# A change to a kernel

A Trainium2 kernel in Tile. Each change is traced through the code before it is run; then its result is given, and at the end why.

## The inputs

From the reference program:

~~~python
D_MODEL = 2048
BATCH = 1
SEQ = 256
DEPTH = 1
CHUNK = 64
EPS = 1e-6
MIX_WIDTH = D_MODEL
SSD_HEAD_DIM = 64
SSD_INNER = MIX_WIDTH // 2
SSD_HEADS = SSD_INNER // SSD_HEAD_DIM
SSD_GROUPS = 2
SSD_STATE = 128
SSD_CONV = 4
SSD_CONV_DIM = SSD_INNER + 2 * SSD_GROUPS * SSD_STATE
FOX_HEAD_DIM = 64
FOX_INNER = MIX_WIDTH - SSD_INNER
FOX_HEADS = FOX_INNER // FOX_HEAD_DIM
Q_BLOCK = 128
PEER_HEADS = 8
PEER_N_KEYS = 128
PEER_N_EXPERTS = PEER_N_KEYS * PEER_N_KEYS
PEER_KEY_DIM = 256
PEER_TOPK = 16
PEER_TOKEN_BLOCK = 128
IN_SPLITS = (SSD_INNER, SSD_CONV_DIM, SSD_HEADS, FOX_INNER, FOX_INNER, FOX_INNER, FOX_HEADS)
IN_PROJ_DIM = sum(IN_SPLITS)
N_MEM = 256
HEAD_DIM = 128
N_ATTN_HEADS = 8
ATTN_WIDTH = N_ATTN_HEADS * HEAD_DIM
CONV_CH = D_MODEL // 2
MIX_WIDTH_2 = ATTN_WIDTH + CONV_CH
IN_WIDTH = 3 * ATTN_WIDTH + 2 * CONV_CH
CONV_K = 31
MOBA_BLOCK = 256
MOBA_TOPK = 3
Q_CHUNK = 64
N_BUCKETS = 32
MAX_DISTANCE = 2048
N_CROSS_HEADS = 4
CROSS_HEAD_DIM = 128
def setup_inputs(seed=0):
    out = dict(first_inputs(seed))
    for name, value in second_inputs(seed + 1).items():
        if name != "x":
            out[name + "_2"] = value
    return out
def setup_inputs(seed=0):
    import zlib
    import numpy as np
    out = dict(_drawn_inputs(seed))
    spreads = {}
    factors = {'g_mix_2': 5.426,
     'conv_b_2': 3.152,
     'conv_ln_g_2': 5.822,
     'conv_ln_b_2': 6.466,
     'g_cross_2': 8.0,
     'g_mem_2': 8.0,
     'g_mlp_2': 9.465,
     'g_final_2': 7.911}
    for name, (base, spread) in spreads.items():
        noise = np.random.default_rng([zlib.crc32(name.encode()), seed]).standard_normal(out[name].shape)
        drawn = base * np.exp(spread * noise) if base else spread * noise
        out[name] = __import__('jax').numpy.asarray(drawn.astype(out[name].dtype))
    for name, factor in factors.items():
        out[name] = (out[name] * factor).astype(out[name].dtype)
    return out
~~~

## The kernel

This version passes the check below. Parts that the changes do not touch are left out, as marked.

~~~python
import math
from collections import deque
from contextlib import ExitStack
import numpy as np
import concourse.bass as bass
from concourse import mybir
F32 = mybir.dt.float32
F32R = mybir.dt.float32r
F16 = mybir.dt.float16
U32 = mybir.dt.uint32
AF = mybir.ActivationFunctionType
OP = mybir.AluOpType
AX = mybir.AxisListType
PSUM = bass.MemoryType.PSUM
DRAM = bass.MemoryType.DRAM
P = 128
T = 256
D = 2048
KD = D // P
EPS = 1e-6
NEG = -1e30
GSCALE = 2.0 ** 15
RATES = (2, 4, 1, 1.2, 1, 2, 2, 2, 3, 6, 6, 6)
VEC = {}
_o = 0
for _n, _w in (
    ("ln1", 16), ("ln2", 16), ("lnf", 16), ("g_mix", 16), ("g_cross", 16), ("g_mem", 16),
    ("g_mlp", 16), ("ssd_norm", 8), ("conv_w", 48), ("conv_b", 12), ("conv_w2", 248),
    ("conv_b2", 8), ("ln_g2", 8), ("ln_b2", 8), ("dtf_b", 32), ("a_log", 16), ("d_skip", 16),
):
    VEC[_n] = (_o, _o + _w)
    _o += _w
NVEC = _o
CON = {}
_o = 0
for _n, _w in (
    ("ident", 128), ("tri", 128), ("ones", 128), ("mask_qk", 256), ("mask_kq", 128),
    ("iota", 128),
):
    CON[_n] = (_o, _o + _w)
    _o += _w
NCON = _o
def build(tc, A, out):
    nc = tc.nc
    mm = nc.tensor.matmul
    es = ExitStack()
    with es:
        const = es.enter_context(tc.tile_pool(name="const", bufs=1))
        main = es.enter_context(tc.tile_pool(name="main", bufs=1))
        wp = es.enter_context(tc.tile_pool(name="wstream", bufs=3))
        ps = es.enter_context(tc.tile_pool(name="psum", bufs=2, space=PSUM))
        dram = es.enter_context(tc.tile_pool(name="dram", bufs=1, space=DRAM))
        lanes = [deque(), deque()]
        turn = [0]
        def later(gen, lane=0):
            lanes[lane].append(gen)
        credit = [0.0]
        def step(n=1):
            if n > 0:
                credit[0] += n
                n = int(credit[0])
                credit[0] -= n
            while n and (lanes[0] or lanes[1]):
                turn[0] ^= 1
                lane = lanes[turn[0]]
                if lane:
                    if next(lane[0], lanes) is lanes:
                        lane.popleft()
                    else:
                        n -= 1
        soon = deque()
        def flush(n=1):
            while n and soon:
                if next(soon[0], soon) is soon:
                    soon.popleft()
                else:
                    n -= 1
        def drain():
            flush(-1)
            step(-1)
        def load_w(src, kt=4, n=512):
            raw = wp.tile([P, 4, 512], F32, name="raw", bufs=3)
            nc.sync.dma_start(raw[:, :kt, :n], src)
            return raw
        def split_w(raw, k0, kt=2, n=512):
            hi = wp.tile([P, 2, 512], F32R, name="whi", bufs=3)
            lo = wp.tile([P, 2, 512], F32R, name="wlo", bufs=3)
            nc.scalar.copy(hi[:, :kt, :n], raw[:, k0 : k0 + kt, :n])
            nc.vector.tensor_sub(
                lo[:, :kt, :n], raw[:, k0 : k0 + kt, :n], hi[:, :kt, :n].bitcast(F32)
            )
            return hi, lo
        def gemm_block(xh, xl, ks, src, evac, rate=2):
            acc = [ps.tile([P, 512], F32, name="acc%d" % t) for t in range(2)]
            n = len(ks)
            for g in range(0, n, 4):
                raw = load_w(src(g // 4))
                for k0 in range(0, 4, 2):
                    hi, lo = split_w(raw, k0)
                    for k in range(2):
                        kk = ks[g + k0 + k]
                        first = g + k0 + k == 0
                        last = g + k0 + k == n - 1
                        for t in range(2):
                            tsl = slice(t * P, t * P + P)
                            mm(acc[t], xh[:, kk, tsl], hi[:, k], start=first, stop=False)
                            mm(acc[t], xh[:, kk, tsl], lo[:, k], start=False, stop=False)
                            mm(acc[t], xl[:, kk, tsl], hi[:, k], start=False, stop=last)
                    flush()
                step(rate)
            after = evac(acc)
            if after is not None:
                next(after)
                soon.append(after)
        def new_hT():
            h = main.tile([P, KD, T], F32R, name="hTh", tag="hTh", bufs=2)
            l = main.tile([P, KD, T], F32R, name="hTl", tag="hTl", bufs=2)
            return h, l
        def scratch(shape, tag):
            return main.tile(shape, F32, name="scr", tag=tag, bufs=2)
        def tp_tile():
            return ps.tile([P, 512], F32, name="tp")
        def mm_tile():
            return ps.tile([P, 512], F32, name="mm")
        def tpose(src, ncols=2):
            tp = tp_tile().rearrange("p (c t) -> p c t", c=2)
            for c in range(ncols):
                for t in range(2):
                    nc.tensor.transpose(tp[:, c, t * P : t * P + P], src(c, t), ident)
            return tp
        def split_x(h, l, c0, tp, n=2, g=None):
            if g is None:
                nc.scalar.copy(h[:, c0 : c0 + n], tp[:, :n])
                nc.vector.tensor_sub(l[:, c0 : c0 + n], tp[:, :n], h[:, c0 : c0 + n].bitcast(F32))
                return
            for c in range(n):
                s = g[:, c0 + c : c0 + c + 1]
                nc.scalar.activation(h[:, c0 + c], tp[:, c], AF.Copy, scale=s)
                nc.vector.scalar_tensor_tensor(
                    l[:, c0 + c], tp[:, c], s, h[:, c0 + c].bitcast(F32), OP.mult, OP.subtract
                )
        def transpose_block(h, l, x, nb, g):
            for c2 in range(0, 4, 2):
                c = nb * 4 + c2
                tp = tpose(lambda j, t: x[:, t, (c + j) * P : (c + j + 1) * P])
                split_x(h, l, c, tp, g=g)
                yield
        def rstd_of(ss, n, name, extra=None):
            tot = main.tile([P, 2], F32, name="rtot", bufs=2)
            nc.vector.tensor_reduce(tot, ss, AX.X, OP.add)
            if extra is not None:
                nc.vector.tensor_mul(tot, tot, extra)
            nc.scalar.activation(tot, tot, AF.Sqrt, bias=epsc, scale=1.0 / n)
            r = main.tile([P, 2], F32, name=name, bufs=1)
            nc.vector.reciprocal(r, tot)
            return r
        def sq_sum(x, acc_col, n=512):
            junk = main.tile([P, 512], F16, name="junk", bufs=1)
            nc.scalar.activation(junk[:, :n], x, AF.Square, accum_out=acc_col)
        con = const.tile([P, NCON], F32)
        vec = const.tile([P, NVEC], F32)
        nc.sync.dma_start(vec, A["vecs"])
        C = {n: con[:, a:b] for n, (a, b) in CON.items()}
        V = {n: vec[:, a:b] for n, (a, b) in VEC.items()}
        ident = C["ident"]
        epsc = const.tile([P, 1], F32)
        nc.vector.memset(epsc, EPS)
        env = dict(locals())
        front(env)
        peer(env)
        second(env)
def phase_pool(tc, name, right=False):
    kw = {"side": "right" if tc.default_side == "left" else "left"} if right else {}
    return tc.tile_pool(name=name, bufs=1, reuse_waits="tile", **kw)
class NS:
    def __init__(self, d):
        self.__dict__.update(d)
def bc(ap, shape):
    return ap.to_broadcast(shape)
def front(env):
    z = NS(env)
    nc, ps, main, wp, A, tc, mm = z.nc, z.ps, z.main, z.wp, z.A, z.tc, z.mm
    V, C, ident = z.V, z.C, z.ident
    es2 = ExitStack()
    fp = es2.enter_context(phase_pool(tc, "fox", True))
    with phase_pool(tc, "ssd", True) as sp:
        xh, xl = z.new_hT()
        xT = z.scratch([P, KD, T], "hTh")
        def load_x(g):
            gs = slice(4 * g, 4 * g + 4)
            nc.sync.dma_start(xT[:, gs], A["xT"][:, gs])
            for k in range(4 * g, 4 * g + 4):
                s = V["ln1"][:, k : k + 1]
                nc.scalar.activation(xh[:, k], xT[:, k], AF.Copy, scale=s)
                nc.vector.scalar_tensor_tensor(
                    xl[:, k], xT[:, k], s, xh[:, k].bitcast(F32), OP.mult, OP.subtract
                )
        def src(nb):
            return lambda g: A["w_in"][nb, g]
        def src0(g):
            load_x(g)
            return A["w_in"][0, g]
        pre0 = []
        def evac0(acc):
            nc.sync.dma_start(z.con, A["cons"])
            for t in range(2):
                xr = z.load_w(A["x"][:, t].rearrange("p (a b) -> p a b", b=512))
                for b in range(4):
                    z.sq_sum(xr[:, b], ss[:, t, b : b + 1])
            pre0.extend(acc)
        ss = main.tile([P, 2, 4], F32, name="ss", bufs=2)
        z.gemm_block(xh, xl, range(16), src0, evac0)
        r = z.rstd_of(ss, D, "rstd1")
        r8 = main.tile([P, 2], F32, name="rstd1q")
        nc.vector.tensor_scalar_mul(r8, r, 0.125)
        mh, ml = z.new_hT()
        wdt = z.load_w(A["w_in_s"], 1)
        cat = fp.tile([P, 2, 32], F32)
        dt = sp.tile([P, 2, 16], F32)
        acc = z.mm_tile()
        for k0 in range(0, 16, 8):
            wh = wp.tile([P, 2, 512], F32R, name="whi", bufs=3)
            wl = wp.tile([P, 2, 512], F32R, name="wlo", bufs=3)
# ... lines 224 to 234 left out
        dT = sp.tile([32, T], F32)
# ... lines 236 to 243 left out
        cum = fp.tile([P, 2, 32], F32)
        cumT = fp.tile([P, 384], F32R)
        sel = fp.tile([P, 32], F32R)
        ea = sp.tile([P, 16], F32)
        def decays():
            cat2 = cat.rearrange("p a b -> p (a b)")
            e = sp.tile([P, 64], F32)
            s = sp.tile([P, 64], F32)
            s2 = sp.tile([P, 64], F32)
            pl = sp.tile([P, 64], F32)
# ... lines 254 to 270 left out
            Ae = sp.tile([P, 16], F32)
# ... lines 272 to 284 left out
            cat0 = sp.tile([P, 32], F32)
# ... lines 286 to 305 left out
        cv = sp.tile([P, 12, T], F32)
# ... lines 307 to 324 left out
        def evac_xbc(nb):
            def f(acc):
                sb = fp.tile([P, 2, 512], F32, name="pre", bufs=2)
                for t in range(2):
                    nc.scalar.activation(sb[:, t], acc[t], AF.Copy, scale=r[:, t : t + 1])
                z.later(conv(nb, sb))
            return f
# ... lines 332 to 335 left out
        sz = sp.tile([P, 2, 1024], F32)
        def evac_z(nb):
            def f(acc):
                for t in range(2):
                    nc.scalar.activation(
                        sz[:, t, nb * 512 : nb * 512 + 512], acc[t], AF.Silu, scale=r[:, t : t + 1]
                    )
            return f
        for nb in range(2):
            z.gemm_block(xh, xl, range(16), src(3 + nb), evac_z(nb))
        def ssd():
            xs = sp.tile([P, 2, 1024], F32)
            xdt = sp.tile([P, 2, 1024], F32)
# ... lines 349 to 361 left out
            Bt = sp.tile([P, 2, P], F32)
# ... lines 363 to 366 left out
            cb = sp.tile([P, 2, 2, P], F32)
# ... lines 368 to 374 left out
            ssg = sp.tile([P, 2, 2], F32)
            yield
            for g in range(2):
                gs = slice(g * 512, g * 512 + 512)
                py = [z.mm_tile() for t in range(2)]
                st = sp.tile([P, 512], F32, name="st", bufs=1)
                for hq in range(2):
                    L = sp.tile([P, 4, 2, P], F32, name="L", bufs=2)
# ... lines 383 to 399 left out
                    xd = sp.tile([P, 4, 64], F32, name="xd", bufs=2)
# ... lines 401 to 423 left out
                for t in range(2):
# ... lines 425 to 431 left out
                    if t:
                        yo = sp.tile([P, 8, 64], F32, name="yo")
# ... lines 434 to 442 left out
            rg = sp.tile([P, 2, 2], F32)
# ... lines 444 to 454 left out
        def tposed(o, sb):
            for c2 in range(0, 4, 2):
                tp = z.tpose(lambda j, t: sb[:, t, (c2 + j) * P : (c2 + j + 1) * P])
                nc.scalar.copy(o[:, c2 : c2 + 2], tp)
                yield
        env["tposed"] = tposed
        def qkv(half, pool):
            sb = {}
            def evac(n):
                def f(acc):
                    if n == "v":
                        sb[n] = pool.tile([P, 2, 512], F32, name="v_f")
                    else:
                        sb[n] = fp.tile([P, 2, 512], F32, name="pre", bufs=2)
# ... lines 469 to 473 left out
                    if n != "v":
                        sb[n] = pool.tile([P, 4, T], F32, name=n + "T")
# ... lines 476 to 480 left out
        def heads(half, qT, kT, v):
            def first(i):
# ... lines 483 to 490 left out
                yield softmax_causal(
                    z, fp, sc,
                    lambda t: (cum[:, t, 16 + h : 17 + h], OP.add, C["mask_qk"][:, P * (1 - t) :]),
                )
            def second(i, s):
                pr, j = divmod(i, 2)
                hp = slice(j * 64, j * 64 + 64)
                pt = transposed(z, fp, s)
                yield
                po = attend(z, pt, v, slice(pr * P, pr * P + P))
                c = 8 + half * 4 + pr
                nc.scalar.copy(mh[hp, c], po[hp, :T])
                nc.vector.tensor_sub(ml[hp, c], po[hp, :T], mh[hp, c].bitcast(F32))
                yield
            return two_by_two(8, first, second)
        args = qkv(0, fp)
        z.drain()
    xp = z.es.enter_context(tc.tile_pool(name="xp", bufs=1))
    x = xp.tile([P, 2, D], F32, name="x")
# ... lines 510 to 516 left out
    def res(nb, ss=None, to=None, g=None):
        sl = slice(nb * 512, nb * 512 + 512)
        def f(acc):
            for t in range(2):
                nc.vector.tensor_add(x[:, t, sl], acc[t], x[:, t, sl])
                if ss is not None:
                    z.sq_sum(x[:, t, sl], ss[:, t, nb : nb + 1])
            yield
            if to is not None:
                yield from z.transpose_block(*to, x, nb, g)
        return f
# ... lines 528 to 531 left out
    ss2 = main.tile([P, 2, 4], F32, name="ss", bufs=2)
# ... lines 533 to 538 left out
def two_by_two(n, first, second):
    prev = None
    for i in range(n + 1):
        s = None
        if i < n:
            for s in first(i):
                yield
        if i:
            yield from second(i - 1, prev)
        prev = s
def softmax_causal(z, pool, sc, bias):
    nc = z.nc
    s = pool.tile([P, 384], F32, name="s_att", bufs=3)
    mx = pool.tile([P, 2], F32, name="mx_att", bufs=2)
    sm = pool.tile([P, 2], F32, name="sm_att", bufs=2)
# ... lines 554 to 564 left out
def transposed(z, pool, s):
    tp = z.tp_tile()
    for j in range(3):
        z.nc.tensor.transpose(tp[:, j * P : j * P + P], s[:, j * P : j * P + P], z.ident)
    pt = pool.tile([P, 384], F32, name="pt_att", bufs=2)
    z.nc.scalar.copy(pt, tp[:, :384])
    return pt
def attend(z, pt, v, vs):
    po = z.mm_tile()
    z.mm(po[:, :T], v[:, 0, vs], pt[:, :T], start=True, stop=False)
    z.mm(po[:, P:T], v[:, 1, vs], pt[:, T:384], start=False, stop=True)
    return po
def peer(env):
# ... lines 578 to 581 left out
    TB = 8
    NC = 32
    es2 = ExitStack()
    rp = es2.enter_context(phase_pool(tc, "route", True))
    with phase_pool(tc, "peer") as pp:
        gsel = pp.tile([P, 2, P], F32)
        i12 = pp.tile([P, 2, 2, P], F32)
        iok = pp.tile([P, 16, 16], F16)
# ... lines 590 to 611 left out
        def top16(src, vals, idx):
            n = src.shape[-1]
            tmp = scr[:, 3, 0:T]
            nc.vector.max(vals[:, 0:8], src)
            nc.vector.max_index(idx[:, 0:8], vals[:, 0:8], src)
            nc.vector.match_replace(tmp[:, :n], vals[:, 0:8], src, -3e38)
            nc.vector.max(vals[:, 8:16], tmp[:, :n])
            nc.vector.max_index(idx[:, 8:16], vals[:, 8:16], tmp[:, :n])
        def route(h, t):
            v = rp.tile([P, 2, 16], F32, name="v_p", bufs=2)
            iu = rp.tile([P, 2, 16], U32, name="iu_p", bufs=2)
# ... lines 623 to 625 left out
            fi = rp.tile([P, 2, 16, 16], F16, name="if_p", bufs=1)
# ... lines 627 to 633 left out
            sc = rp.tile([P, 16], F32, name="sc_p", bufs=2)
            pu = rp.tile([P, 16], U32, name="pu_p", bufs=2)
# ... lines 636 to 638 left out
            ab = rp.tile([P, 2, 16], U32, name="ab_p", bufs=2)
            nc.vector.tensor_scalar(ab[:, 0], pu, 4, None, OP.logical_shift_right)
            nc.vector.tensor_scalar(ab[:, 1], pu, 15, None, OP.bitwise_and)
            abf = rp.tile([P, 2, 16], F16, name="abf_p", bufs=2)
            nc.scalar.copy(abf, ab)
            eq = rp.tile([P, 2, 16, 16], F16, name="eq_p", bufs=1)
# ... lines 645 to 653 left out
            mx = rp.tile([P, 1], F32, name="mx_p", bufs=2)
            sm = rp.tile([P, 1], F32, name="sm_p", bufs=2)
# ... lines 656 to 659 left out
        i1T = pp.tile([P, T], F16)
        i2T = pp.tile([P, T], F16)
        gh = pp.tile([P, T], F16)
        gl = pp.tile([P, T], F16)
        iota = pp.tile([P, P, TB], F16)
# ... lines 665 to 681 left out
        def gates(q, Ga, Gb, t0):
            tsl = slice(t0, t0 + TB)
            sh = [P, NC, TB]
            B = pp.tile([P, P, TB], F16, name="ohB", bufs=2)
            nc.vector.tensor_tensor(B, iota, i2T[:, tsl].unsqueeze(1).to_broadcast([P, P, TB]), OP.is_equal)
            Ao = pp.tile([P, NC, TB], F16, name="ohA", bufs=2)
            Ag = pp.tile([P, 2, NC, TB], F16, name="ohAg", bufs=2)
# ... lines 689 to 700 left out
                if q == 0:
                    nc.vector.tensor_mul(Ga[:, :, tsl], pg[:, :16], Ga[:, :, tsl])
                else:
                    nc.scalar.copy(Ga[:, :, tsl], pg[:, :16])
                nc.scalar.copy(Gb[:, :, tsl], pg[:, 16:])
                return
            pg = z.mm_tile().rearrange("p (t i) -> p t i", i=2 * NC)
            for t in range(TB):
                mm(pg[:, t], B[:, :, t], Ag[:, :, t], start=True, stop=True)
            pg = pg.rearrange("p t (a i) -> p a i t", a=2)
            for G, i0 in ((Ga, 0), (Gb, 16)):
                Gv = G[:, :, tsl]
                nc.scalar.copy(Gv, pg[:, 0, i0 : i0 + 16])
                nc.vector.tensor_add(Gv, pg[:, 1, i0 : i0 + 16], Gv)
        def up(e, evac, rate=1):
            for nb in range(4):
                def f(acc, nb=nb):
                    ge = [pp.tile([P, 512], F32, name="ge_p", bufs=3) for t in range(2)]
                    for t in range(2):
                        nc.scalar.activation(ge[t], acc[t], AF.Gelu, scale=r2[:, t : t + 1])
                    yield
                    if evac is None:
                        for t in range(2):
                            nc.sync.dma_start(a2d[:, t, nb * 512 : nb * 512 + 512], ge[t])
                        return
                    for c2 in range(0, 4, 2):
                        tp = z.tpose(lambda j, t: ge[t][:, (c2 + j) * P : (c2 + j + 1) * P])
                        evac(nb * 4 + c2, tp)
                        yield
                z.gemm_block(th, tl, range(16), lambda g: A["peer_u"][e * 4 + nb, g], f, rate)
        def add(nb):
            def f(acc):
                for t in range(2):
                    xx = x[:, t, nb * 512 : nb * 512 + 512]
                    nc.vector.scalar_tensor_tensor(xx, acc[t], 1.0 / GSCALE, xx, OP.mult, OP.add)
            return f
        def down(e, wh, wl, fin=None, rate=1):
            for nb in range(4):
                z.gemm_block(wh, wl, range(16), lambda g: A["peer_v"][e, nb, g], (fin or add)(nb), rate)
        slots = [pp.tile([P, 16, T], F32, name="G%d" % i) for i in range(3)]
        def all_gates(q):
            for t0 in range(0, T, TB):
                gates(q, slots[2 * q % 3], slots[(2 * q + 1) % 3], t0)
                yield
        def routing(nb):
            for h in range(2 * nb, 2 * nb + 2):
                for t in range(2):
                    yield from route(h, t)
            if nb == 3:
                selected()
                yield
        for nb in range(4):
            z.gemm_block(th, tl, range(16), lambda g: A["wq"][nb, g], scores(nb), RATES[0])
        a2d = z.dram.tile([P, 2, D], F32)
        for e in range(2):
            def evac0(c, tp, e=e):
                nc.scalar.copy(slots[2 * e][:, c : c + 2], tp)
            up(e, evac0, RATES[1 + e])
            if e == 0:
                z.later(all_gates(0))
        up(2, None, RATES[3])
        z.drain()
        es2.close()
        def split(src):
            wh, wl = z.new_hT()
            for c in range(0, 16, 2):
                nc.scalar.copy(wh[:, c : c + 2], src[:, c : c + 2])
                nc.vector.tensor_sub(wl[:, c : c + 2], src[:, c : c + 2], wh[:, c : c + 2].bitcast(F32))
            return wh, wl
        def product():
            for c in range(0, 16, 4):
                src = slots[1][:, c : c + 4]
                nc.vector.tensor_mul(src, src, slots[2][:, c : c + 4])
                yield
        def product2(a2):
            for c in range(0, 16, 2):
                tp = z.tpose(lambda j, t: a2[:, t, (c + j) * P : (c + j + 1) * P])
                nc.vector.tensor_mul(slots[2][:, c : c + 2], tp, slots[2][:, c : c + 2])
                yield
        wh, wl = split(slots[0])
        z.later(product())
        z.later(all_gates(1))
        down(0, wh, wl, rate=RATES[4])
        wh, wl = split(slots[1])
        a2 = pp.tile([P, 2, D], F32, name="a2", tag="G1")
        nc.sync.dma_start(a2, a2d)
        z.later(product2(a2))
        down(1, wh, wl, rate=RATES[5])
        z.drain()
        wh, wl = split(slots[2])
        slots[1] = pp.tile([P, 16, T], F32, name="G1", tag="G1")
        z.later(all_gates(2))
        down(2, wh, wl)
        def memory_norm():
            ssm = main.tile([P, 2, 4], F32, name="ssm", bufs=1)
            for t in range(2):
                mn = z.load_w(A["mem"][:, t].rearrange("p (a b) -> p a b", b=512))
                for b in range(4):
                    z.sq_sum(mn[:, b], ssm[:, t, b : b + 1])
                    yield
            env["rm"] = z.rstd_of(ssm, D, "rstdm")
        for e in range(3, 8):
            if e % 2 == 0:
                z.drain()
            wh, wl = z.new_hT()
            def evac1(c, tp, e=e, wh=wh, wl=wl):
                g = slots[e % 3][:, c : c + 2]
                nc.vector.tensor_mul(g, tp, g)
                nc.scalar.copy(wh[:, c : c + 2], g)
                nc.vector.tensor_sub(wl[:, c : c + 2], g, wh[:, c : c + 2].bitcast(F32))
            up(e, evac1)
            if e == 4:
                z.later(all_gates(3))
            if e == 6:
                z.later(memory_norm())
            if e < 7:
                down(e, wh, wl)
        z.drain()
        lnf = pp.tile([P, D], F32, name="lnf", tag="G0")
        nc.sync.dma_start(lnf, A["lnf"].partition_broadcast(P))
        sa = main.tile([P, 2, 4], F32, name="ss", bufs=2)
        sb = main.tile([P, 2, 4], F32, name="ssb", bufs=1)
        nh, nl = z.new_hT()
        def fin(nb):
            def f(acc):
                sl = slice(nb * 512, nb * 512 + 512)
                for t in range(2):
                    xx = x[:, t, sl]
                    nc.vector.scalar_tensor_tensor(xx, acc[t], 1.0 / GSCALE, xx, OP.mult, OP.add)
                    z.sq_sum(xx, sa[:, t, nb : nb + 1])
                    nc.vector.tensor_mul(xx, xx, lnf[:, sl])
                    z.sq_sum(xx, sb[:, t, nb : nb + 1])
                yield
                yield from z.transpose_block(nh, nl, x, nb, V["g_mix"])
            return f
        down(7, wh, wl, fin)
        r0 = z.rstd_of(sa, D, "rstd3")
        r0s = main.tile([P, 2], F32, name="rstd3s")
        nc.vector.tensor_mul(r0s, r0, r0)
        r1 = z.rstd_of(sb, D, "rstd4", extra=r0s)
        nc.vector.tensor_mul(r1, r1, r0)
        def scaled():
            for t in range(2):
                nc.vector.tensor_scalar_mul(x[:, t], x[:, t], r0[:, t : t + 1])
                yield
        z.soon.append(scaled())
        env["nh"], env["nl"] = nh, nl
        env["rn"] = r1
def second(env):
    z = NS(env)
    nc, ps, main, wp, A, tc, mm = z.nc, z.ps, z.main, z.wp, z.A, z.tc, z.mm
    V, C, ident, x = z.V, z.C, z.ident, z.x
    res = env["res"]
    nh, nl, r = z.nh, z.nl, z.rn
    tposed = env["tposed"]
    with phase_pool(tc, "mix2") as fp:
        mh, ml = z.new_hT()
        def src(nb):
            return lambda g: A["w_in2"][nb, g]
        ap = ExitStack()
        att = ap.enter_context(phase_pool(tc, "att2", True))
        rb = fp.tile([33, 8], F32)
        nc.vector.memset(rb[32:33], NEG)
        nc.sync.dma_start(rb[0:32], A["rel_bias"])
        scr = fp.tile([P, 2, 512], F32, name="scr", tag="uv", bufs=2)
        bk, bv = scr[:33, 0, :384], scr[:8, 1, :384]
        nc.sync.dma_start(bk, A["bucket"])
        bias = att.tile([P, 8, T], F32)
        bd = z.dram.tile([8, P, 384], F32)
        pb = z.mm_tile()
        mm(pb[:8, :384], rb, bk, start=True, stop=True)
        nc.scalar.copy(bv, pb[:8, :384])
        nc.sync.dma_start(bd, bv.unsqueeze(1).to_broadcast([8, P, 384]))
        for h in range(8):
            nc.sync.dma_start(bias[:, h], toeplitz(bd[h]))
        hc = fp.tile([P, 8, T + 30], F32, name="hc")
        nc.vector.memset(hc[:, :, :30], 0.0)
        cc = fp.tile([P, 8, T], F32, name="cc")
        def conv(half):
            for c in range(half * 4, half * 4 + 4):
                w = V["conv_w2"][:, c * 31 : c * 31 + 31]
                o = cc[:, c]
                nc.vector.tensor_scalar(o, hc[:, c, 0:T], w[:, 0:1], V["conv_b2"][:, c : c + 1], OP.mult, OP.add)
                for tap in range(1, 31):
                    nc.vector.scalar_tensor_tensor(
                        o, hc[:, c, tap : tap + T], w[:, tap : tap + 1], o, OP.mult, OP.add
                    )
                    if tap % 3 == 0:
                        yield
        def norm_conv():
            pm = z.mm_tile()
            for c in range(8):
                mm(pm[:, :T], C["ones"], cc[:, c], start=c == 0, stop=c == 7)
            mu = fp.tile([P, T], F32, name="mu")
            nc.vector.tensor_scalar_mul(mu, pm[:, :T], 1.0 / 1024)
            yield
            pv = z.mm_tile()
            for c in range(0, 8, 2):
                for j in range(2):
                    nc.vector.tensor_sub(cc[:, c + j], cc[:, c + j], mu)
                sq = fp.tile([P, 2, T], F32, name="sq", tag="ug", bufs=1)
                nc.scalar.activation(sq, cc[:, c : c + 2], AF.Square)
                for j in range(2):
                    mm(pv[:, :T], C["ones"], sq[:, j], start=c + j == 0, stop=c + j == 7)
            rv = fp.tile([P, T], F32, name="rv")
            nc.scalar.activation(rv, pv[:, :T], AF.Sqrt, bias=z.epsc, scale=1.0 / 1024)
            nc.vector.reciprocal(rv, rv)
            yield
            for c in range(8):
                nc.vector.tensor_mul(cc[:, c], cc[:, c], rv)
                nc.scalar.activation(
                    cc[:, c], cc[:, c], AF.Silu, bias=V["ln_b2"][:, c : c + 1], scale=V["ln_g2"][:, c : c + 1]
                )
                nc.scalar.copy(mh[:, 8 + c], cc[:, c])
                nc.vector.tensor_sub(ml[:, 8 + c], cc[:, c], mh[:, 8 + c].bitcast(F32))
                if c % 2:
                    yield
        for half in range(2):
            uv = fp.tile([P, 2, 512], F32, name="uv", bufs=2)
            ug = fp.tile([P, 2, 512], F32, name="ug", bufs=1)
            def ev(acc, uv=uv):
                for t in range(2):
                    nc.scalar.activation(uv[:, t], acc[t], AF.Copy, scale=r[:, t : t + 1])
            def eg(acc, half=half, uv=uv, ug=ug):
                for t in range(2):
                    nc.scalar.activation(ug[:, t], acc[t], AF.Sigmoid, scale=r[:, t : t + 1])
                    nc.vector.tensor_mul(uv[:, t], uv[:, t], ug[:, t])
                yield
                yield from tposed(hc[:, half * 4 : half * 4 + 4, 30:], uv)
                z.later(conv(half))
                if half:
                    z.later(norm_conv())
            z.gemm_block(nh, nl, range(16), src(half * 2), ev, RATES[6])
            z.gemm_block(nh, nl, range(16), src(half * 2 + 1), eg, RATES[6])
        def qkv(half):
            sb = {}
            def evac(n):
                def f(acc):
                    if n == "v":
                        pre = sb[n] = att.tile([P, 2, 512], F32, name="v_m", bufs=2)
                    else:
                        pre = fp.tile([P, 2, 512], F32, name="uv", bufs=2)
                    for t in range(2):
                        nc.scalar.activation(pre[:, t], acc[t], AF.Copy, scale=r[:, t : t + 1])
                    yield
                    if n != "v":
                        sb[n] = att.tile([P, 4, T], F32, name=n + "T", bufs=2)
                        yield from tposed(sb[n], pre)
                return f
            for i, n in enumerate("qkv"):
                z.gemm_block(nh, nl, range(16), src(4 + 3 * half + i), evac(n), RATES[7 + half])
            return half, sb["q"], sb["k"], sb["v"]
        sc8 = 128 ** -0.5
        def heads(half, qT, kT, v):
            def first(j):
                h = half * 4 + j
                sc = z.mm_tile()
                for t in range(2):
                    o, n = t * P, (t + 1) * P
                    mm(sc[:, o : o + n], qT[:, j, t * P : t * P + P], kT[:, j, :n], start=True, stop=True)
                yield
                yield softmax_causal(z, att, sc, lambda t: (sc8, OP.mult, bias[:, h, P * (1 - t) :]))
            def second(j, s):
                h = half * 4 + j
                pt = transposed(z, att, s)
                yield
                po = attend(z, pt, v, slice(j * P, j * P + P))
                nc.scalar.copy(mh[:, h], po[:, :T])
                nc.vector.tensor_sub(ml[:, h], po[:, :T], mh[:, h].bitcast(F32))
                yield
            return two_by_two(4, first, second)
        args = qkv(0)
        z.later(heads(*args), 1)
        args = qkv(1)
        z.later(heads(*args), 1)
        while len(z.lanes[1]) > 1:
            z.step()
        for nb in range(4):
            z.gemm_block(mh, ml, range(4), lambda g: A["w_out2"][nb, 0], res(nb), RATES[9])
        meh, mel = z.new_hT()
        def load_mem(g):
            mT = fp.tile([P, 4, T], F32, name="mT", tag="uv", bufs=2)
            nc.sync.dma_start(mT, A["memT"][:, 4 * g : 4 * g + 4])
            for c in range(4):
                k = 4 * g + c
                s = V["g_mem"][:, k : k + 1]
                nc.scalar.activation(meh[:, k], mT[:, c], AF.Copy, scale=s)
                nc.vector.scalar_tensor_tensor(
                    mel[:, k], mT[:, c], s, meh[:, k].bitcast(F32), OP.mult, OP.subtract
                )
            return A["w_c"][1, g]
        ctile = {}
        def ev(n, rs):
            def f(acc):
                sb = fp.tile([P, 2, 512], F32, name="c_" + n, tag="uv", bufs=2)
                for t in range(2):
                    nc.scalar.activation(sb[:, t], acc[t], AF.Copy, scale=rs[:, t : t + 1])
                yield
                if n == "v":
                    ctile[n] = sb
                    return
                o = fp.tile([P, 4, T], F32, name="c_T" + n, tag={"q": "uv", "k": "ug"}[n], bufs={"q": 2, "k": 1}[n])
                ctile[n] = o
                yield from tposed(o, sb)
            return f
        z.gemm_block(meh, mel, range(16), load_mem, ev("k", z.rm), RATES[10])
        while z.lanes[1]:
            z.step()
        ap.close()
        cp = ap.enter_context(phase_pool(tc, "cross", True))
        for nb in range(4):
            z.gemm_block(mh, ml, range(4, 8), lambda g: A["w_out2"][nb, 1], res(nb), RATES[11])
        z.drain()
        ss = main.tile([P, 2, 4], F32, name="ss", bufs=2)
        qh = cp.tile([P, KD, T], F32R, name="c_h")
        ql = cp.tile([P, KD, T], F32R, name="c_l")
        for nb in range(4):
            z.gemm_block(
                mh, ml, range(8, 16), lambda g: A["w_out2"][nb, 2 + g], res(nb, ss, (qh, ql), V["g_cross"])
            )
        r5 = z.rstd_of(ss, D, "rstd5")
        z.gemm_block(qh, ql, range(16), lambda g: A["w_c"][0, g], ev("q", r5))
        ohl = fp.tile([P, 2, 4, T], F32R, name="c_o", tag="cc")
        oh, ol = ohl[:, 0], ohl[:, 1]
        pts = fp.tile([P, 4, 2 * T], F32, name="c_p", tag="hc")
        def weights(h):
            qT, kT = ctile["q"], ctile["k"]
            sc = z.mm_tile()
            for t in range(2):
                mm(sc[:, t * T : t * T + T], qT[:, h, t * P : t * P + P], kT[:, h], start=True, stop=True)
            yield
            mx = cp.tile([P, 2], F32, name="mx_c", bufs=2)
            sm = cp.tile([P, 2], F32, name="sm_c", bufs=2)
            s = cp.tile([P, 2, T], F32, name="s_c", bufs=2)
            nc.vector.tensor_reduce(mx, sc.rearrange("p (t m) -> p t m", t=2), AX.X, OP.max)
            nc.vector.tensor_scalar_mul(mx, mx, -sc8)
            for t in range(2):
                nc.scalar.activation(
                    s[:, t], sc[:, t * T : t * T + T], AF.Exp, bias=mx[:, t : t + 1], scale=sc8,
                    accum_out=sm[:, t : t + 1],
                )
            nc.vector.reciprocal(sm, sm)
            for t in range(2):
                nc.vector.tensor_scalar_mul(s[:, t], s[:, t], sm[:, t : t + 1])
            yield
            tp = z.tp_tile()
            for t in range(2):
                for m in range(2):
                    o = m * T + t * P
                    nc.tensor.transpose(tp[:, o : o + P], s[:, t, m * P : m * P + P], ident)
            nc.scalar.copy(pts[:, h], tp)
            yield
        z.flush(-1)
        for h in range(4):
            z.later(weights(h), h % 2)
        z.gemm_block(meh, mel, range(16), lambda g: A["w_c"][2, g], ev("v", z.rm), 3)
        z.drain()
        v = ctile["v"]
        for h in range(4):
            po = z.mm_tile()
            for m in range(2):
                mm(
                    po[:, :T], v[:, m, h * P : h * P + P], pts[:, h, m * T : m * T + T],
                    start=m == 0, stop=m == 1,
                )
            nc.scalar.copy(oh[:, h], po[:, :T])
            nc.vector.tensor_sub(ol[:, h], po[:, :T], oh[:, h].bitcast(F32))
        ss = main.tile([P, 2, 4], F32, name="ss", bufs=2)
        fh, fl = z.new_hT()
        for nb in range(4):
            z.gemm_block(oh, ol, range(4), lambda g: A["wo_c"][nb, g], res(nb, ss, (fh, fl), V["g_mlp"]))
        r = z.rstd_of(ss, D, "rstd6")
        z.flush(-1)
        ap.close()
    with phase_pool(tc, "mlp") as fp:
        gf = fp.tile([P, D], F32)
        nc.sync.dma_start(gf, A["g_final"].partition_broadcast(P))
        ss = main.tile([P, 2, 4], F32, name="ss", bufs=2)
        for q in range(4):
            hh, hl = z.new_hT()
            for nb in range(4):
                def f(acc, nb=nb, hh=hh, hl=hl):
                    sb = fp.tile([P, 2, 512], F32, name="hid", bufs=2)
                    for t in range(2):
                        nc.scalar.activation(sb[:, t], acc[t], AF.Relu, scale=r[:, t : t + 1])
                    nc.scalar.activation(sb, sb, AF.Square)
                    yield
                    for c2 in range(0, 4, 2):
                        tp = z.tpose(lambda j, t: sb[:, t, (c2 + j) * P : (c2 + j + 1) * P])
                        z.split_x(hh, hl, nb * 4 + c2, tp)
                        yield
                z.gemm_block(fh, fl, range(16), lambda g: A["w1"][q * 4 + nb, g], f)
            for nb in range(4):
                z.gemm_block(hh, hl, range(16), lambda g: A["w2"][nb, q * 4 + g], res(nb, ss if q == 3 else None))
        r = z.rstd_of(ss, D, "rstd7")
        for nb in range(4):
            sl = slice(nb * 512, nb * 512 + 512)
            for t in range(2):
                nc.vector.scalar_tensor_tensor(x[:, t, sl], x[:, t, sl], r[:, t : t + 1], gf[:, sl], OP.mult, OP.mult)
                nc.sync.dma_start(z.out[0, t * P : t * P + P, sl], x[:, t, sl])
def toeplitz(rows):
    return bass.AP(rows.tensor, rows.offset + 127, [[383, P], [1, T]])
def tiles(w):
    K, N = w.shape
    return np.ascontiguousarray(w.reshape(K // 512, 4, P, N // 512, 512).transpose(3, 0, 2, 1, 4))
def feat(v):
    v = np.asarray(v)
    n = v.shape[0] // P
    return v.reshape((n, P) + v.shape[1:]).transpose((1, 0) + tuple(range(2, v.ndim + 1))).reshape(P, -1)
# ... lines 1110 to 1127 left out
def layout(I):
    A = {}
# ... lines 1130 to 1183 left out
def kernel(**inputs):
# ... lines 1185 to 1189 left out
    for name, a in layout({n: np.asarray(a) for n, a in inputs.items()}).items():
        a = np.ascontiguousarray(a)
        arrays[f"in_{name}_dram"] = a
        A[name] = nc.dram_tensor(f"in_{name}_dram", a.shape, mybir.dt.from_np(a.dtype), kind="ExternalInput").ap()
    out = nc.dram_tensor("out_0_dram", (1, T, D), F32, kind="ExternalOutput").ap()
# ... lines 1195 to 1199 left out
~~~

## The check

Each version is built for the chip and then run in the instruction-level simulator with its race detector on. The run must end, and the outputs must be finite and agree with the reference within bounds. A version can fail by a data race, a semaphore race, a deadlock, NaN or inf, wrong values, a read of memory that it has not written, or a refusal by the build. The simulator fills memory that was never written with NaN and refuses most reads of bytes that still belong to an earlier tile. Tile gives a tile its slot at its first write; tiles of one tag take their slots in the order in which the code first writes them, while other ready work may be reordered; a deadlock over slots is found when the kernel is built. The race detector takes semaphore waits and drains, with what follows from them, as order. Queue order serves between TensorE's matmuls and transposes, except in the row-tile case below; on another engine it does not order a compute instruction's write after an earlier compute instruction's read, whatever the distance. It also counts as data races, when nothing orders them, two engines on one PSUM bank and 32-partition quadrant, reads included; two matmuls from different row tiles of one tiling mode into one bank and quadrant; and two Pool instructions in which different Q7 cores both read or both write the same 16 partitions, the cores being counted from each operand's start partition. A wait on an engine's compute instruction covers its earlier compute instructions. Most reads of SBUF or PSUM bytes last written under another tensor's name are refused, padding included.

## Change 1, to the kernel above

~~~diff
--- before.py
+++ after.py
@@ -20,7 +20,7 @@
 EPS = 1e-6
 NEG = -1e30
 GSCALE = 2.0 ** 15
-RATES = (2, 4, 1, 1.2, 1, 2, 2, 2, 3, 6, 6, 6)
+RATES = (2, 4, 1, 1.2, 1, 2, 2, 2, 3, 4, 4, 4)
 VEC = {}
 _o = 0
 for _n, _w in (
@@ -898,7 +898,7 @@
             for c in range(0, 8, 2):
                 for j in range(2):
                     nc.vector.tensor_sub(cc[:, c + j], cc[:, c + j], mu)
-                sq = fp.tile([P, 2, T], F32, name="sq", tag="ug", bufs=1)
+                sq = fp.tile([P, 2, T], F32, name="sq", bufs=1)
                 nc.scalar.activation(sq, cc[:, c : c + 2], AF.Square)
                 for j in range(2):
                     mm(pv[:, :T], C["ones"], sq[:, j], start=c + j == 0, stop=c + j == 7)
~~~

### Trace

1. Hunks.
 - Hunk 1: `RATES[9..11]` go from 6 to 4. These are the rates of the `w_out2` blocks on `range(4)`, the `w_c[1]` block, and the `w_out2` blocks on `range(4, 8)`. Only the number of generator steps traced per four k-tiles changes.
 - Hunk 2: in `norm_conv`, `sq` ([P,2,T] F32, 2048 bytes per partition) loses `tag="ug"` and gets its own tag `sq` with one slot in pool `mix2`.

2. Hunk 1, heads. Could a gemm read `mh` before the generator that writes it is traced? `while len(z.lanes[1]) > 1: z.step()` finishes heads 0-3 before `range(4)`. `while z.lanes[1]: z.step()` finishes heads 4-7 before `ap.close()` and `range(4, 8)`. Neither loop depends on a rate, so both orders stand.

3. Hunk 1, convolution. Chunks 8-15 of `mh` come from `norm_conv` in lane 0, and `z.drain()` stands before the `range(8, 16)` blocks. The `hc` and `cc` tags pass to `c_p` and `c_o` later still, after that drain. A rate of 4 only moves steps into later blocks. Fractional credit stays at 0 for integer rates.

4. Hunk 1 and `ug`. At the lower rate, might `norm_conv` be traced after `ev("k")` takes `ug` for `c_Tk`? With the shared tag, a late `sq` would wait for `c_Tk`, whose readers in `weights` are traced later. Under the new tag `sq` waits only for the previous `sq`, read by the two `pv` matmuls of its own trip. Trips c = 0, 2, 4, 6 each write 2048 bytes and read both halves, so no cycle arises; `ug` itself goes from half 0 to half 1 to `c_Tk`, each read out before the next.

5. Operands of the renamed tile. `nc.scalar.activation(sq, cc[:, c : c + 2], AF.Square)` writes all of `sq` before `mm(pv[:, :T], C["ones"], sq[:, j], ...)`. No unwritten byte is read, and the dtype and shape are as before.

6. Space. The new tag adds 2048 bytes while `att2` and `mix2` are both open. The Trainium skill's SBUF page gives 224 KiB active less 16 KiB of descriptor scratch, about 208 KiB or 212,992 bytes. Pools open together, per partition, are summed next with small tiles padded to 32 bytes.
 - `const`: con 896 columns = 3584; vec 516 columns = 2064, padded 2080; epsc 32. Sum 5696.
 - `main`: hTh 2 x 16384, hTl 2 x 16384, junk 1024, and about 512 of small tiles (rtot, ss, ssm, ssb, the rstd names). Sum about 67,072.
 - `wstream`: raw 3 x 8192, whi 3 x 4096, wlo 3 x 4096. Sum 49,152.
 - `xp`: 16,384.
 - Subtotal 138,304.

7. `mix2`: rb 32, uv 2 x 4096, hc 8 x 286 x 4 = 9152, cc 8192, mu 1024, rv 1024, ug 4096, making 31,712; with `sq` 2048 it is 33,760 + 1000 or so; this last figure needs exact addition.

8. Correction of step 7: 32 + 8192 + 9152 + 8192 + 1024 + 1024 + 4096 = 32,712 bytes for the old tags. The `sq` tag brings it to 34,760.
 - `att2`: bias 8192, v_m 2 x 4096, qT 2 x 4096, kT 2 x 4096, s_att 3 x 1536 = 4608, pt_att 2 x 1536 = 3072, mx and sm 128. Sum 40,576.
 - Before: 138,304 + 32,712 + 40,576 = 211,592, which is 1400 under the limit.
 - After: 213,640, which is 648 over.

9. Does padding alone make the excess? With no padding at all, the small tiles shrink by about 430 bytes (main 288, const 44, att2 96), leaving an excess of roughly 200. Hidden parts of `softmax_causal`, or an rstd tile in omitted lines, could only add. The `cross` phase is smaller: 32,768 + 4096 + 128 in place of 40,576. As a cross-check, the printed tiles of `peer` with `route` come to 70,144 + 3328 on the same base, about 211,776, also just under 212,992. That agrees with the limit used.

10. Remaining doubt: the skill states "about 208 KiB", and omitted lines hide where `fox` closes; if it stayed open the sum would only grow. Ordering, slots and operands raise no fault. The certain-looking event is the allocation of `att2` beside the enlarged `mix2`, met at build before any instruction runs. The forecast is a refusal for lack of SBUF space.

Verdict before the run: the build refuses it (chance of passing: 12 in 100).

### Result

The version passed the check.

## Why change 1 passed

A near version deadlocked:

~~~text
DeadlockException: Deadlock detected!
Tile sq_19543 (needed by I-19544, InstActivation from kernel.py::902) is waiting for a slot of tag 'ug' of pool 'mix2' (bufs=1); all of that tag's slots are held by c_Tk_19447.
Tile whi_19735 (needed by I-19737, InstTensorCopy from kernel.py::88) is waiting for a slot of tag 'whi' (without tag= or offset=, a tile's tag is its name) of pool 'wstream' (bufs=3); all of that tag's slots are held by whi_19685, whi_19701, whi_19719.
[cut]
~~~

From that version to this one:

~~~diff
--- before.py
+++ after.py
@@ -899,5 +899,5 @@
                 for j in range(2):
                     nc.vector.tensor_sub(cc[:, c + j], cc[:, c + j], mu)
-                sq = fp.tile([P, 2, T], F32, name="sq", tag="ug", bufs=1)
+                sq = fp.tile([P, 2, T], F32, name="sq", bufs=1)
                 nc.scalar.activation(sq, cc[:, c : c + 2], AF.Square)
                 for j in range(2):
~~~

The weak place is `norm_conv`, traced late. Change 1's lower rates advance lane 0 by fewer steps per gemm. The near version's message shows what this leads to: `sq_19543` waits for tag `ug` (bufs=1), held by `c_Tk_19447`, so that `sq` was first written after `ev("k")` had taken the slot.

That wait cannot end. By the code, `c_Tk` is released only after `weights` reads `kT`. `weights` also needs `qT`, computed from `qh`, which follows the `w_out2` blocks on `range(8, 16)`. Those read `mh[:, 8 + c]`, which `norm_conv` writes only after `sq`. The `whi` line in the message is likely the blocked gemm stream behind this cycle.

`sq = fp.tile([P, 2, T], F32, name="sq", bufs=1)` removes the edge. Each `sq` now waits only for the previous one, whose readers are the two `pv` matmuls just traced. `ug` then passes from half 0 to half 1 to `c_Tk`.

The deciding rule, slots granted by tag at first write, is the check's; the holder is named by the message. The kernel before change 1 also had `tag="ug"`; its rate of 6 brought the `sq` writes ahead of `c_Tk`, as its pass implies.

The new tag's 2048 bytes fit: the build accepted them.

On a chip. No chip run of this version is shown, and a pass in the simulator leaves that open.

The trace in hindsight. Step 8 went wrong. It "corrects" step 7 with "32 + 8192 + 9152 + 8192 + 1024 + 1024 + 4096 = 32,712", but those terms add to 31,712, the figure step 7 already had. The new sum was not re-added. Step 7 had already slipped where it put "+ 1000 or so" on its right 33,760: no tile in its list accounts for those bytes.

With `sq`, `mix2` is 33,760, not 34,760. On the trace's own terms, 138,304 + 33,760 + 40,576 = 212,640, which is just under about 208 KiB instead of 648 over. Before the change the sum is 210,592. The printed shapes gave this before any run.

Step 9 builds on the false excess: its "roughly 200" over without padding does not exist. Its `peer` and `route` sum, 211,776, is right but tests only the limit, not the sum for `mix2`. Step 10 then calls the refusal "certain-looking", though its limit is "about 208 KiB" and the margin is a few hundred bytes.

Step 3's "Fractional credit stays at 0" is also false, without effect: the 16 calls of `up(2, None, RATES[3])` at 1.2 leave about 0.2 of credit, which integer rates carry along and never spend.

Step 4 was right: it named the wait of a late `sq` on `c_Tk` and closed it with the new tag.

To carry over. When a tile leaves a shared one-slot tag for its own, check that the old tag's late holder no longer blocks it, and add the pools open together twice when the margin is under a few KiB.
